# A change to a kernel

A Trainium2 kernel in raw Bass. Each change is traced through the code before it is run; then its result is given, and at the end why.

## The inputs

From the reference program:

~~~python
D_MODEL = 1024
BATCH = 1
SEQ = 256
DEPTH = 2
CHUNK = 64
HEAD_DIM = 64
N_Q_HEADS = D_MODEL // HEAD_DIM
GQA_GROUP = 8
N_KV_HEADS = N_Q_HEADS // GQA_GROUP
WINDOW = 128
WIN_CHUNKS = WINDOW // CHUNK
ROPE_THETA = 10000.0
CONV_CHANNELS = D_MODEL
CONV_WIDTH = 31
D_FF = 2816
FFN_CONV_WIDTH = 3
EPS = 1e-5
NEG_INF = -1e30
ATTN_W = N_Q_HEADS * HEAD_DIM
KV_W = N_KV_HEADS * HEAD_DIM
IN_PROJ = ATTN_W + 2 * KV_W + 2 * CONV_CHANNELS + 2 * D_MODEL
SPLITS = (ATTN_W, ATTN_W + KV_W, ATTN_W + 2 * KV_W, ATTN_W + 2 * KV_W + 2 * CONV_CHANNELS)
kernel_name = 'hybrid_swa_sink_conformer_conv_convffn'
_drawn_inputs = setup_inputs
def setup_inputs(seed: int = 0) -> dict:
    key = jax.random.key(seed)
    ks = jax.random.split(key, 20)
    f32 = jnp.float32
    def nrm(k, shape, scale):
        return jax.random.normal(k, shape, f32) * scale
    x = jax.random.normal(ks[0], (BATCH, SEQ, D_MODEL), f32)
    stream_offset = jax.random.randint(ks[1], (BATCH,), 0, 64, dtype=jnp.int32) * CHUNK
    positions = stream_offset[:, None] + jnp.arange(SEQ, dtype=jnp.int32)[None, :]
    return {
        'x': x,
        'positions': positions,
        'attn_norm_g': 1.0 + nrm(ks[2], (DEPTH, D_MODEL), 0.02),
        'w_in': nrm(ks[3], (DEPTH, D_MODEL, IN_PROJ), D_MODEL ** -0.5),
        'attn_sinks': nrm(ks[4], (DEPTH, N_Q_HEADS), 0.5),
        'w_attn_o': nrm(ks[5], (DEPTH, ATTN_W, D_MODEL), ATTN_W ** -0.5),
        'conv_dw_w': nrm(ks[6], (DEPTH, CONV_WIDTH, CONV_CHANNELS), CONV_WIDTH ** -0.5),
        'conv_dw_b': nrm(ks[7], (DEPTH, CONV_CHANNELS), 0.02),
        'conv_ln_g': 1.0 + nrm(ks[8], (DEPTH, CONV_CHANNELS), 0.02),
        'conv_ln_b': nrm(ks[9], (DEPTH, CONV_CHANNELS), 0.02),
        'w_conv_o': nrm(ks[10], (DEPTH, CONV_CHANNELS, D_MODEL), CONV_CHANNELS ** -0.5),
        'w_out': nrm(ks[11], (DEPTH, D_MODEL, D_MODEL), D_MODEL ** -0.5),
        'ffn_norm_g': 1.0 + nrm(ks[12], (DEPTH, D_MODEL), 0.02),
        'w_ffn_up': nrm(ks[13], (DEPTH, D_MODEL, 2 * D_FF), D_MODEL ** -0.5),
        'ffn_dw_w': nrm(ks[14], (DEPTH, FFN_CONV_WIDTH, 2 * D_FF), FFN_CONV_WIDTH ** -0.5),
        'ffn_dw_b': nrm(ks[15], (DEPTH, 2 * D_FF), 0.02),
        'w_ffn_down': nrm(ks[16], (DEPTH, D_FF, D_MODEL), D_FF ** -0.5),
        'final_norm_g': 1.0 + nrm(ks[17], (D_MODEL,), 0.02),
    }
def setup_inputs(seed=0):
    import zlib
    import numpy as np
    out = dict(_drawn_inputs(seed))
    spreads = {}
    factors = {'attn_norm_g': 4.548,
     'attn_sinks': 8.0,
     'conv_dw_b': 2.673,
     'conv_ln_g': 4.945,
     'conv_ln_b': 5.633,
     'ffn_norm_g': 2.891,
     'ffn_dw_b': 2.8,
     'final_norm_g': 2.871}
    for name, (base, spread) in spreads.items():
        noise = np.random.default_rng([zlib.crc32(name.encode()), seed]).standard_normal(out[name].shape)
        drawn = base * np.exp(spread * noise) if base else spread * noise
        out[name] = __import__('jax').numpy.asarray(drawn.astype(out[name].dtype))
    for name, factor in factors.items():
        out[name] = (out[name] * factor).astype(out[name].dtype)
    return out
~~~

## The kernel

This version passes the check below. Parts that the changes do not touch are left out, as marked.

~~~python
import concourse.bass as bass
from concourse import mybir
from contextlib import ExitStack
DEPTH, D_MODEL, SEQ = 2, 1024, 256
CHUNK, HEAD_DIM, N_HEADS, N_KV = 64, 64, 16, 2
CONV_WIDTH, D_FF = 31, 2816
THETA, EPS = 10000.0, 1e-5
P = 128
NT = D_MODEL // P
T = SEQ
FT = D_FF // P
N_CHUNKS = SEQ // CHUNK
N_PAIRS = N_HEADS // 2
GROUPS = N_CHUNKS * N_KV
GROUP_PAIRS = N_PAIRS // N_KV
BLOCKS = 16
UNIT = BLOCKS * P
RING = 3
U_GLU, U_KV, U_Q, U_GATE = 0, 8, 9, 13
U_AO, U_CO, U_OUT, U_FFN = 21, 25, 29, 33
FFN_STEPS = FT // 2
UNITS = U_FFN + 3 * FFN_STEPS
AHEAD = 2
PIECES = 4
# ... lines 25 to 30 stand in the diff
PA_SINK = PA_CW + NT * CONV_WIDTH
PA_FW = PA_SINK + N_PAIRS
NPAR = PA_FW + 2 * FT * 4
C_FREQ, C_EPS, C_HALFPI, C_GAIN, C_SWAP, C_ID = 0, 1, 2, 4, 20, 148
NCONST, NEARLY = 276, 20
TAPS = CONV_WIDTH
CONV_STEPS = TAPS * NT // 2
ROUNDING = 1.5 * 2.0 ** 23
PI_BELOW = 3.1415925
ANGLE_SCALES = (2 ** 20, 2 ** 10, 1)
TABLE_STEPS = 4 + 5 * len(ANGLE_SCALES)
def pi_parts(scale):
    import numpy as np
    rest, parts = np.float64(2 * np.pi * scale), []
    for _ in range(2):
        unit = 2.0 ** (np.floor(np.log2(rest)) - 11)
        parts.append(float(np.floor(rest / unit) * unit))
        rest = rest - parts[-1]
    return parts + [float(np.float32(rest))]
def hybrid_encoder(nc, x_in, pos_in, const_in, par_in, gf_in, w_in, y_out):
# ... lines 51 to 53 left out
    with ctx:
        def sb(name, shape, dt=f32):
            return ctx.enter_context(nc.sbuf_tensor(name, shape, dt))
        def pb(name):
            return ctx.enter_context(nc.psum_tensor(name, [P, 2, T], f32))
        def sem(name):
            return ctx.enter_context(nc.semaphore(name))
        raw = [sb(f"raw{s}", [P, UNIT]) for s in range(RING)]
        whi = [sb(f"whi{s}", [P, UNIT], f32r) for s in range(RING)]
        wlo = [sb(f"wlo{s}", [P, UNIT], f32r) for s in range(RING)]
        x = sb("x", [P, NT, T])
        hh, hl = sb("hh", [P, NT, T], f32r), sb("hl", [P, NT, T], f32r)
        oh, ol = sb("oh", [P, NT, T], f32r), sb("ol", [P, NT, T], f32r)
        uh, ul = sb("uh", [P, NT, T], f32r), sb("ul", [P, NT, T], f32r)
# ... lines 68 to 73 stand in the diff
        upad = sb("upad", [P, NT, CONV_WIDTH - 1 + T])
        cv = sb("cv", [P, NT, T])
        gate = sb("gate", [P, 2, NT, T])
        qk = sb("qk", [P, 4096])
        qr = qk[0:HEAD_DIM, :].rearrange("p (i c o t) -> p i c o t", i=N_PAIRS, c=N_CHUNKS, o=2)
        sq = qk[:, 0:2048].rearrange("p (n t) -> p n t", n=NT)
        h32 = qk[:, 2048:4096].rearrange("p (n t) -> p n t", n=NT)
        fbuf = qk[:, 2048:4096].rearrange("p (a n t) -> p a n t", a=2, n=4)
        kvraw = sb("kvraw", [P, 2, T])
        kr = sb("kr", [HEAD_DIM, N_KV, T])
        vwin = sb("vwin", [P, N_CHUNKS, P])
        probs = [sb(f"probs{i}", [P, GROUP_PAIRS, P]) for i in range(2)]
        probsT = [sb(f"probsT{i}", [P, GROUP_PAIRS, P]) for i in range(2)]
        top = sb("top", [P, GROUPS, GROUP_PAIRS, 2])
        less_top = sb("less_top", [P, GROUPS, GROUP_PAIRS, 2])
        mass = sb("mass", [P, GROUPS, GROUP_PAIRS, 2])
        whole, share = sb("whole", [P, GROUPS, GROUP_PAIRS]), sb("share", [P, GROUPS, GROUP_PAIRS])
        lnv, rstd = sb("lnv", [P, T]), sb("rstd", [P, T])
# ... lines 92 to 95 left out
        ang, aabs = sb("ang", [P, 2, P])[:, :, :], sb("aabs", [P, 2, P])[:, :, :]
        pu = [pb(f"pu{s}") for s in range(RING)]
        ps = [pb(f"ps{i}") for i in range(2)]
        pt, po, pc = pb("pt"), pb("po"), pb("pc")
        down = [ps[0], ps[1], pt, pc]
        swish = [pt, pc]
        outputs = po[:, 0, :].rearrange("p (b t) -> p b t", b=GROUP_PAIRS)
        raw_in = [sem(f"raw_in{s}") for s in range(RING)]
        piece_in = [[sem(f"piece_in{s}_{p}") for p in range(PIECES)] for s in range(RING)]
        hi_ready = [sem(f"hi_ready{s}") for s in range(RING)]
        lo_ready = [sem(f"lo_ready{s}") for s in range(RING)]
        unit_done = [sem(f"unit_done{s}") for s in range(RING)]
        x_in_s = [sem(f"x_in{p}") for p in range(NT // 2)]
        c_in, matrices_in, pos_s, gf_in_s = sem("const_in"), sem("matrices_in"), sem("pos_in"), sem("gf_in")
        par_in_s = [sem(f"par_in{l}") for l in range(DEPTH)]
# ... lines 111 to 116 stand in the diff
        kv_raw, q_raw, rot_done, rope_ab, rope_done = sem("kv_raw"), sem("q_raw"), sem("rot_done"), sem("rope_ab"), sem("rope_done")
        vt_done, v_ready = sem("vt_done"), sem("v_ready")
        s_done, mx_step, exp_done, den_step, p_ready = sem("s_done"), sem("mx_step"), sem("exp_done"), sem("den_step"), sem("p_ready")
        tr_done, pt_ready, pv_done, oh_ready, ol_ready = sem("tr_done"), sem("pt_ready"), sem("pv_done"), sem("oh_ready"), sem("ol_ready")
        xc_ready, t_ready, silu_ready, uh_ready, ul_ready = sem("xc_ready"), sem("t_ready"), sem("silu_ready"), sem("uh_ready"), sem("ul_ready")
        gate_ready, m_step = sem("gate_ready"), sem("m_step")
        down_zero, down_done, up_ready, f_conv0, f_tap, f_silu, f_ready, fh_ready, fl_ready = [
            sem(n) for n in ("down_zero", "down_done", "up_ready", "f_conv0", "f_tap", "f_silu", "f_ready", "fh_ready", "fl_ready")]
        y_ready, y_out_s = sem("y_ready"), sem("y_out")
        def uses(l, u):
            return l * USES + u // RING
        def finished(l, u):
            return uses(l, u) + 1
        def hi_count(n):
            return n + PIECES
        def lo_count(s, n):
            return n + POOL_PIECES[s]
        def result_read(l, u):
            if u < U_KV:
                return u_ready, l * NT + u + 1
            if u < U_GATE:
                return rope_ab, l * 10 + 2 * (u - U_KV) + 1
            if u < U_AO:
                return gate_ready, l * NT + u - U_GATE + 1
            if u < U_CO:
                return m_step, l * 12 + u - U_AO + 1
# ... lines 143 to 147 left out
        def _(sp):
            def load_unit(s, at):
                sp.dma_start(raw[s][:, :], w_in[at, :, :].rearrange("a p n -> p (a n)")).then_inc(raw_in[s], 16)
            def load_piece(s, p):
                at = slice(p * PIECE, (p + 1) * PIECE)
# ... lines 153 to 163 left out
            for r in range(1, DEPTH * USES):
                for s in range(RING):
                    sp.wait_ge(lo_ready[s], lo_count(s, r - 1))
                    if r == 1 and POOL_PIECES[s] < PIECES:
                        sp.wait_ge(late_low, PIECES - POOL_PIECES[s])
                    load_unit(s, slice(r * RING + s, r * RING + s + 1))
            for p in range(NT // 2):
                sp.wait_ge(y_ready, 2 * p + 2)
                sp.dma_start(y_out[:, 2 * p:2 * p + 2, :], h32[:, 2 * p:2 * p + 2, :]).then_inc(y_out_s, 16)
            sp.wait_ge(y_out_s, 16 * (NT // 2))
# ... lines 174 to 179 stand in the diff
                nc.gpsimd.tensor_tensor(wlo[s][:, :], raw[s][:, :], whi[s][:, :].bitcast(f32), ALU.subtract).then_inc(lo_ready[s], 1)
            for s in range(RING):
                for p in range(POOL_PIECES[s]):
                    at = slice(p * PIECE, (p + 1) * PIECE)
                    pool.wait_ge(hi_ready[s], p + 1)
                    nc.gpsimd.tensor_tensor(wlo[s][:, at], raw[s][:, at], whi[s][:, at].bitcast(f32), ALU.subtract).then_inc(lo_ready[s], 1)
            for l in range(DEPTH):
                if l > 0:
                    split_low(2, l * USES)
                for r in range(1, U_FFN // RING):
# ... lines 190 to 193 left out
                if l < DEPTH - 1:
# ... lines 195 to 197 left out
        def _(act):
            A = nc.scalar.activation
            act.dma_start(const[:, 0:NEARLY], const_in[:, 0:NEARLY]).then_inc(c_in, 16)
            def split_high(l, s, n):
                act.wait_ge(raw_in[s], (l * USES + n) * 16)
                act.wait_ge(unit_done[s], l * USES + n)
                A(whi[s][:, :], raw[s][:, :], ACT.Copy).then_inc(hi_ready[s], 1)
            def next_high(l, u):
                if u + RING < UNITS:
                    split_high(l, (u + RING) % RING, (u + RING) // RING)
            def high_piece(s, p):
                at = slice(p * PIECE, (p + 1) * PIECE)
                act.wait_ge(piece_in[s][p], 16)
                A(whi[s][:, at], raw[s][:, at], ACT.Copy).then_inc(hi_ready[s], 1)
            def load_roots():
                act.preload_act_table_set("natural_log_exp_and_others")
            def inverse_root(bank, stats, roots, out):
                act.wait_ge(stat_done, stats)
# ... lines 216 to 221 stand in the diff
                    last = A(uh[:, t, :], src[:, t % 2, :], ACT.Copy, scale=gain)
                last.then_inc(uh_ready, 1)
            def high_pair(high, ready, before, p, src):
                act.wait_ge(h32_ready, before + 2 * p + 2)
                A(high[:, 2 * p:2 * p + 2, :], src, ACT.Copy).then_inc(ready, 1)
            def square(p):
                A(sq[:, 2 * p:2 * p + 2, :], x[:, 2 * p:2 * p + 2, :], ACT.Square).then_inc(sq_ready, 1)
            load_roots()
# ... lines 230 to 239 left out
            inverse_root(po[:, 0, :], 1, 1, rstd[:, :])
            for p in range(NT // 2):
                if p < NT // 2 - 1:
                    high_piece(1, p + 1)
                high_pair(hh, hh_ready, 0, p, down[p][:, :, :])
# ... lines 245 to 248 left out
            for l in range(DEPTH):
                par = par_all[:, l * NPAR:(l + 1) * NPAR]
                if l > 0:
                    for p in range(NT // 2):
                        high_pair(hh, hh_ready, l * 2 * NT, p, down[p][:, :, :])
                    split_high(l, 2, 0)
                for i in range(NT):
                    u = U_GLU + i
# ... lines 257 to 262 left out
                    A(kvraw[:, i % 2, :], pu[u % RING][:, 1, :], ACT.Tanh, scale=0.5).then_inc(glu_tanh, 1)
                    if i == NT - 1 and l == 0:
                        act.wait_ge(table, TABLE_STEPS)
                        A(sin[:, :], ang, ACT.Sin).then_inc(act_table, 1)
                        A(cos[:, :], aabs, ACT.Sin, scale=-1.0, bias=const[:, C_HALFPI:C_HALFPI + 1]).then_inc(act_table, 1)
# ... lines 268 to 271 left out
                A(kvraw[:, 0, :], pu[u % RING][:, 0, :], ACT.Copy, scale=HEAD_DIM ** -0.5)
                A(kvraw[:, 1, :], pu[u % RING][:, 1, :], ACT.Copy).then_inc(kv_raw, 1)
                next_high(l, u)
                for i in range(4):
# ... lines 276 to 279 left out
                    A(qraw[i % 2], pu[u % RING][:, :, :], ACT.Copy).then_inc(q_raw, 1)
                    if i == 1:
                        act.wait_ge(vt_done, l + 1)
                        A(vwin[0:CHUNK, 0, :], po[0:CHUNK, 0, 0:P], ACT.Copy).then_inc(v_ready, 1)
                        A(vwin[:, 1:N_CHUNKS, :], po[:, :, :].rearrange("p a (b t) -> p (a b) t", t=P)[:, 1:N_CHUNKS, :], ACT.Copy).then_inc(v_ready, 1)
                    next_high(l, u)
                def evict_transposed(n):
                    act.wait_ge(tr_done, l * GROUPS + n + 1)
                    A(probsT[n % 2][:, :, :], pt[:, :, :].rearrange("p a (b t) -> p (a b) t", t=P), ACT.Copy).then_inc(pt_ready, 1)
                def high_of_o(n):
                    c, g = n % N_CHUNKS, n // N_CHUNKS
                    act.wait_ge(pv_done, l * GROUPS + n + 1)
                    A(oh[:, 4 * g:4 * g + 4, CHUNK * c:CHUNK * c + CHUNK], outputs, ACT.Copy).then_inc(oh_ready, 1)
                def exps(n):
                    keys = CHUNK if n % N_CHUNKS == 0 else P
                    g = n // N_CHUNKS
                    act.wait_ge(mx_step, (l * GROUPS + n) * 3 + 3)
                    scores = ps[n % 2][:, :, :].rearrange("p a (b t) -> p (a b) t", t=P)
                    A(mass[:, n, :, 0], mass[:, n, :, 0], ACT.Exp)
                    for j in range(GROUP_PAIRS):
                        last = A(probs[n % 2][:, j, 0:keys], scores[:, j, 0:keys], ACT.Exp,
                                 bias=less_top[:, n, j, 0:1], accum_out=mass[:, n, j, 1:2])
                    last.then_inc(exp_done, 1)
                def probabilities(n):
                    keys = CHUNK if n % N_CHUNKS == 0 else P
                    act.wait_ge(den_step, (l * GROUPS + n) * 2 + 2)
                    for j in range(GROUP_PAIRS):
                        pr = probs[n % 2][:, j, 0:keys]
                        last = A(pr, pr, ACT.Copy, scale=share[:, n, j:j + 1])
                    last.then_inc(p_ready, 1)
                for i in range(NT):
# ... lines 311 to 314 left out
                    if i >= 2:
                        high_of_o(i - 2)
                    probabilities(i)
                    if i == 4:
                        act.wait_ge(rope_done, l * 10 + 10)
                    act.wait_ge(unit_done[u % RING], finished(l, u))
                    A(gate[:, :, i, :], pu[u % RING][:, :, :], ACT.Tanh, scale=0.5).then_inc(gate_ready, 1)
                    next_high(l, u)
# ... lines 323 to 333 stand in the diff
                for p in range(NT // 2):
                    act.wait_ge(t_ready, l * 4 + p + 1)
                    if p >= 2:
                        act.wait_ge(ul_ready, l * 12 + 4 + p - 1)
                    for t in (2 * p, 2 * p + 1):
                        last = A(swish[p % 2][:, t % 2, :], cv[:, t, :], ACT.Silu, scale=par[:, PA_LG + t:PA_LG + t + 1],
                                 bias=par[:, PA_LB + t:PA_LB + t + 1])
                    last.then_inc(silu_ready, 1)
                next_high(l, U_AO + 3)
                for i in range(4):
                    act.wait_ge(m_step, l * 12 + 4 + 2 * i + 2)
                    A(hh[:, 2 * i:2 * i + 2, :], pu[(U_CO + i) % RING][:, :, :], ACT.Copy, scale=0.5).then_inc(hh_ready, 1)
                    next_high(l, U_CO + i)
                for i in range(4):
                    act.wait_ge(x_ready, l * 8 + i + 1)
# ... lines 349 to 354 stand in the diff
                    act.wait_ge(up_ready, k + 1)
                    if before is not None:
                        act.wait_ge(f_ready, before)
                    for half, col in ((0, gcol), (1, vcol)):
                        A(fbuf[:, ab, half, :], up[:, ab, half, :], ACT.Identity, scale=par[:, col + 2:col + 2 + 1],
                          bias=par[:, col + 3:col + 3 + 1]).then_inc(f_conv0, 1)
                    if split is not None:
                        split()
                    act.wait_ge(f_tap, k * 4 + 3)
                    A(fbuf[:, ab, 2, :], fbuf[:, ab, 0, :], ACT.Silu).then_inc(f_silu, 1)
                def hidden_high(k, ab, parity):
                    act.wait_ge(f_ready, k + 1)
                    A(fh[:, 2 * parity + ab, :], fbuf[:, ab, 3, :], ACT.Copy).then_inc(fh_ready, 1)
                base = l * FT
                hidden_tile(base, 0, PA_FW, PA_FW + FT * 4, None, lambda: next_high(l, U_FFN))
                hidden_high(base, 0, 0)
                hidden_tile(base + 1, 1, PA_FW + 4, PA_FW + FT * 4 + 4, None, lambda: next_high(l, U_FFN + 1))
                hidden_high(base + 1, 1, 0)
                def ffn_step(j, parity, last):
# ... lines 374 to 378 left out
                    hidden_tile(k + 1, 1, col + 4, col + FT * 4 + 4, k, None if last else lambda: split_high(l, 0, j + 12))
                    hidden_high(k + 1, 1, parity)
                    if not last:
# ... lines 382 to 385 left out
                ffn_step(FFN_STEPS - 2, 1, False)
                ffn_step(FFN_STEPS - 1, 0, True)
                if l < DEPTH - 1:
                    for s in range(AHEAD):
                        split_high(l, s, USES)
                load_roots()
                for i in range(4):
                    act.wait_ge(x_ready, l * 8 + 4 + i + 1)
# ... lines 394 to 399 stand in the diff
                        A(x[:, 2 * i:2 * i + 2, :], down[i][:, :, :], ACT.Copy).then_inc(x_kept, 1)
                inverse_root(po[:, 0, :], l * 4 + 5, l * 3 + 4, rstd[:, :])
        @block.vector
        def _(dve):
            V = nc.vector
            V.memset(vwin[CHUNK:P, 0, :], 0.0).then_inc(setup, 1)
            done = [0]
            def step(instruction):
# ... lines 408 to 416 left out
            def gained_low(l, p):
                dve.wait_ge(uh_ready, l * 12 + p + 1)
                for t in (2 * p, 2 * p + 1):
                    gain = const[:, C_GAIN + l * NT + t:C_GAIN + l * NT + t + 1]
                    last = V.scalar_tensor_tensor(ul[:, t, :], down[p][:, t % 2, :], gain, uh[:, t, :].bitcast(f32),
                                                  ALU.mult, ALU.subtract)
                last.then_inc(ul_ready, 1)
            def normalise(l):
                dve.wait_ge(rstd_ready, l * 3 + 1)
                def low(p):
                    dve.wait_ge(hh_ready, l * 8 + p + 1)
                    V.tensor_tensor(hl[:, 2 * p:2 * p + 2, :], down[p][:, :, :],
                                    hh[:, 2 * p:2 * p + 2, :].bitcast(f32), ALU.subtract).then_inc(hl_ready, 1)
# ... lines 430 to 446 left out
            step(V.tensor_copy(pu[2][:, 0, :], pos_i))
            step(V.tensor_scalar(ang, pu[2][:, 0, :], const[:, C_FREQ:C_FREQ + 1], None, ALU.mult))
            angle_reduced(ANGLE_SCALES[0], pu[2][:, 0, :])
            for l in range(DEPTH):
                par = par_all[:, l * NPAR:(l + 1) * NPAR]
                normalise(l)
                if l == 0:
                    for p in range(POOL_PIECES[2], PIECES):
                        at = slice(p * PIECE, (p + 1) * PIECE)
                        dve.wait_ge(hi_ready[2], p + 1)
                        V.tensor_tensor(wlo[2][:, at], raw[2][:, at], whi[2][:, at].bitcast(f32), ALU.subtract).then_inc(late_low, 1)
                dve.wait_ge(unit_done[U_GLU % RING], finished(l, U_GLU))
                V.tensor_tensor(pu[U_GLU % RING][:, :, :], pu[U_GLU % RING][:, :, :],
# ... lines 460 to 469 left out
                def glu(i):
                    u = U_GLU + i
                    dve.wait_ge(glu_tanh, l * NT + i + 1)
                    V.scalar_tensor_tensor(upad[:, i, CONV_WIDTH - 1:], kvraw[:, i % 2, :], 1.0, pu[u % RING][:, 0, :],
                                           ALU.add, ALU.mult).then_inc(u_ready, 1)
                def conv(first, last):
                    for n in range(first, last):
                        pair, k = n // TAPS, n % TAPS
                        for j in range(2):
                            t = 2 * pair + j
                            w = par[:, PA_CW + t * CONV_WIDTH + k:PA_CW + t * CONV_WIDTH + k + 1]
                            sums = pc[:, j, :]
                            if n:
                                dve.wait_ge(conv_step, l * 2 * CONV_STEPS + 2 * n + j - 1)
                            if k == 0:
                                dve.wait_ge(u_ready, l * NT + t + 1)
                                V.tensor_scalar(sums, upad[:, t, 0:T], w, par[:, PA_CB + t:PA_CB + t + 1], ALU.mult, ALU.add).then_inc(conv_step, 1)
                            else:
                                out = sums if k < TAPS - 1 else cv[:, t, :]
                                V.scalar_tensor_tensor(out, upad[:, t, k:k + T], w, sums, ALU.mult, ALU.add).then_inc(conv_step, 1)
                glu(0)
                if l == 0:
                    angle_reduced(ANGLE_SCALES[1], po[:, 1, :])
                    angle_reduced(ANGLE_SCALES[2], po[:, 1, :])
# ... lines 494 to 501 left out
                def rotate(n, src, tiles, scale, outs):
                    a, b = rope_a[:, 0:tiles, :], pt[:, 0:tiles, :]
                    c = cos[:, :].unsqueeze(1).to_broadcast([P, tiles, T])
                    s = sin[:, :].unsqueeze(1).to_broadcast([P, tiles, T])
                    if n:
                        dve.wait_ge(rope_done, l * 10 + 2 * n)
                    V.scalar_tensor_tensor(a, src, scale, c, ALU.mult, ALU.mult).then_inc(rope_ab, 1)
# ... lines 509 to 511 left out
                    for odd in range(2):
                        rows = slice(64 * odd, 64 * odd + 64)
                        split = [v[rows].rearrange("p n (c t) -> p n c t", c=N_CHUNKS) for v in (a, b)]
# ... lines 515 to 517 left out
                rotate(0, pu[U_KV % RING][:, 0:1, :], 1, HEAD_DIM ** -0.5, [kr[:, g:g + 1, :].rearrange("p n (c t) -> p n c t", c=N_CHUNKS) for g in range(N_KV)])
                conv(42, 47)
                for i in range(4):
                    dve.wait_ge(q_raw, l * 4 + i + 1)
                    rotate(1 + i, pu[(U_Q + i) % RING][:, :, :], 2, 1.0, [qr[:, 2 * i:2 * i + 2, :, odd, :] for odd in range(2)])
                    if i < 3:
                        conv(47 + 4 * i, 51 + 4 * i)
                def maxima(n):
                    keys = CHUNK if n % N_CHUNKS == 0 else P
                    scores = ps[n % 2][:, :, :].rearrange("p a (b t) -> p (a b) t", t=P)[:, :, 0:keys]
                    first = (l * GROUPS + n) * 3
                    dve.wait_ge(s_done, l * GROUPS + n + 1)
                    V.tensor_reduce(top[:, n, :, 0], scores, AX.X, ALU.max).then_inc(mx_step, 1)
                    dve.wait_ge(mx_step, first + 1)
                    V.tensor_reduce(less_top[:, n, :, 0], top[:, n, :, :], AX.X, ALU.max, negate=True).then_inc(mx_step, 1)
                    dve.wait_ge(mx_step, first + 2)
                    V.tensor_reduce(mass[:, n, :, 0], less_top[:, n, :, :], AX.X, ALU.add).then_inc(mx_step, 1)
                def denominators(n):
                    keys = CHUNK if n % N_CHUNKS == 0 else P
                    first = (l * GROUPS + n) * 2
                    dve.wait_ge(exp_done, l * GROUPS + n + 1)
                    V.tensor_reduce(whole[:, n, :], mass[:, n, :, :], AX.X, ALU.add).then_inc(den_step, 1)
                    dve.wait_ge(den_step, first + 1)
# ... lines 541 to 543 left out
                def low_of_o(n):
                    c, g = n % N_CHUNKS, n // N_CHUNKS
                    dve.wait_ge(oh_ready, l * GROUPS + n + 1)
                    at = (slice(0, P), slice(4 * g, 4 * g + 4), slice(CHUNK * c, CHUNK * c + CHUNK))
                    V.tensor_tensor(ol[at], outputs, oh[at].bitcast(f32), ALU.subtract).then_inc(ol_ready, 1)
                step_now = 59
                for i in range(GROUPS):
# ... lines 551 to 558 left out
                low_of_o(GROUPS - 2)
                low_of_o(GROUPS - 1)
                def merge_attention(i):
                    u = U_AO + i
# ... lines 563 to 565 left out
                    V.scalar_tensor_tensor(g0, g0, 1.0, pu[u % RING][:, :, :], ALU.add, ALU.mult).then_inc(m_step, 1)
# ... lines 567 to 569 left out
                dve.wait_ge(stat_done, l * 4 + 2)
                for p in range(NT // 2):
                    c2 = cv[:, 2 * p:2 * p + 2, :]
                    V.tensor_tensor(c2, c2, ps[0][:, 0, :].unsqueeze(1).to_broadcast([P, 2, T]), ALU.subtract).then_inc(xc_ready, 1)
                merge_attention(2)
                dve.wait_ge(rstd_ready, l * 3 + 2)
                for p in range(NT // 2):
                    c2 = cv[:, 2 * p:2 * p + 2, :]
                    dve.wait_ge(xc_ready, l * 4 + p + 1)
                    V.tensor_tensor(c2, c2, ps[1][:, 1, :].unsqueeze(1).to_broadcast([P, 2, T]), ALU.mult).then_inc(t_ready, 1)
                for p in range(NT // 2):
                    dve.wait_ge(silu_ready, l * 4 + p + 1)
                    V.tensor_copy(uh[:, 2 * p:2 * p + 2, :], swish[p % 2][:, :, :]).then_inc(uh_ready, 1)
                    dve.wait_ge(uh_ready, l * 12 + 4 + p + 1)
                    V.tensor_tensor(ul[:, 2 * p:2 * p + 2, :], swish[p % 2][:, :, :], uh[:, 2 * p:2 * p + 2, :].bitcast(f32),
# ... lines 585 to 587 left out
                for bank in down:
                    last = V.memset(bank[:, :, :], 0.0)
                last.then_inc(down_zero, 1)
                for i in range(4):
# ... lines 592 to 594 left out
                    y = pu[u % RING][:, :, :]
# ... lines 596 to 599 left out
                    V.scalar_tensor_tensor(hl[:, 2 * i:2 * i + 2, :], y, 0.5, hh[:, 2 * i:2 * i + 2, :].bitcast(f32),
# ... lines 601 to 604 left out
                def input_low(p):
                    dve.wait_ge(uh_ready, l * 12 + 8 + p + 1)
                    V.tensor_tensor(ul[:, 2 * p:2 * p + 2, :], h32[:, 2 * p:2 * p + 2, :],
                                    uh[:, 2 * p:2 * p + 2, :].bitcast(f32), ALU.subtract).then_inc(ul_ready, 1)
                for i in range(4):
# ... lines 610 to 612 left out
                    V.tensor_tensor(x2, pu[u % RING][:, :, :], x2, ALU.add).then_inc(x_ready, 1)
# ... lines 614 to 620 left out
                def scale_up(s, ab, done_value):
                    dve.wait_ge(unit_done[s], done_value)
                    V.tensor_tensor(up[:, ab, :, :], pu[s][:, :, :], rstd[:, :].unsqueeze(1).to_broadcast([P, 2, T]),
                                    ALU.mult).then_inc(up_ready, 1)
                def hidden_tile(k, ab, gcol, vcol):
                    for m in range(4):
# ... lines 627 to 634 left out
                        last = V.scalar_tensor_tensor(acc, up[:, ab, half, 0:T - shift], par[:, col:col + 1], acc,
# ... lines 636 to 643 left out
                scale_up(0, 0, finished(l, U_FFN))
# ... lines 645 to 647 left out
                scale_up(1, 1, finished(l, U_FFN + 1))
                hidden_low(k0, 0, 0)
                hidden_tile(k0 + 1, 1, PA_FW + 4, PA_FW + FT * 4 + 4)
                def ffn_step(j, parity, last):
# ... lines 652 to 660 left out
                    if not last:
# ... lines 662 to 668 left out
                for i in range(4):
# ... lines 670 to 674 left out
                    if l < DEPTH - 1 and i:
                        gained_low(l + 1, i - 1)
                if l < DEPTH - 1:
                    gained_low(l + 1, 3)
            dve.wait_ge(rstd_ready, DEPTH * 3 + 1)
            dve.wait_ge(gf_in_s, 16)
            for t in range(NT):
                V.scalar_tensor_tensor(h32[:, t, :], down[t // 2][:, t % 2, :], gf[:, t:t + 1], rstd[:, :], ALU.mult, ALU.mult).then_inc(y_ready, 1)
        @block.tensor
        def _(pe):
            MM = nc.tensor.matmul
            def product(out, s, block, hi, lo, start, stop, accumulate=False):
                w = slice(block * P, block * P + P)
# ... lines 688 to 712 stand in the diff
                    for k in (2 * p, 2 * p + 1):
                        for m in range(2):
# ... lines 715 to 727 stand in the diff
                def parts_ready(high, high_before, low, low_before):
                    def ready(p):
                        pe.wait_ge(high, high_before + p + 1)
                        pe.wait_ge(low, low_before + p + 1)
                    return ready
                def swap_halves(n, src, tiles):
                    if n:
                        pe.wait_ge(rope_done, l * 10 + 2 * n)
                    MM(pt[:, 0:tiles, :], swap, src, start=True, stop=True).then_inc(rot_done, 1)
                def scores(n):
                    c, g = n % N_CHUNKS, n // N_CHUNKS
                    keys = slice(max(c - 1, 0) * CHUNK, (c + 1) * CHUNK)
                    pe.wait_ge(rope_done, l * 10 + (6 if g == 0 else 10))
                    if n >= 2:
                        pe.wait_ge(exp_done, l * GROUPS + n - 1)
                    bank = ps[n % 2][:, :, :].rearrange("p a (b t) -> p (a b) t", t=P)
                    for j in range(GROUP_PAIRS):
                        last = MM(bank[:, j, 0:keys.stop - keys.start], qr[:, GROUP_PAIRS * g + j, c, :, :],
                                  kr[:, g, keys], start=True, stop=True)
                    last.then_inc(s_done, 1)
                def transpose_probs(n):
                    pe.wait_ge(p_ready, l * GROUPS + n + 1)
                    pe.wait_ge(rope_done, l * 10 + 10)
                    if n:
                        pe.wait_ge(pt_ready, l * GROUPS + n)
                    bank = pt[:, :, :].rearrange("p a (b t) -> p (a b) t", t=P)
                    for j in range(GROUP_PAIRS):
                        last = nc.tensor.transpose(bank[:, j, :], probs[n % 2][:, j, :], ident)
                    last.then_inc(tr_done, 1)
                def values(n):
                    c, g = n % N_CHUNKS, n // N_CHUNKS
                    pe.wait_ge(v_ready, l * 2 + 2)
                    pe.wait_ge(pt_ready, l * GROUPS + n + 1)
                    if n:
                        pe.wait_ge(ol_ready, l * GROUPS + n)
                    for odd in range(2):
                        rows, queries = slice(64 * odd, 64 * odd + 64), slice(CHUNK * odd, CHUNK * odd + CHUNK)
# ... lines 765 to 776 stand in the diff
                        piece_ready(U_GLU, p)
                    elif p == 0:
                        pe.wait_ge(hi_ready[U_GLU], hi_count(l * USES))
                        pe.wait_ge(lo_ready[U_GLU], lo_count(U_GLU, l * USES))
                    pe.wait_ge(uh_ready, l * 12 + p + 1)
                    pe.wait_ge(ul_ready, l * 12 + p + 1)
                def second_parts(p):
                    if l == 0:
                        piece_ready(U_GLU + 1, p)
                    elif p == 0:
                        pe.wait_ge(hi_ready[U_GLU + 1], hi_count(l * USES))
                        pe.wait_ge(lo_ready[U_GLU + 1], lo_count(U_GLU + 1, l * USES))
                    h_ready(p)
                def piece_ready(s, p):
                    pe.wait_ge(hi_ready[s], p + 1)
                    if p < POOL_PIECES[s]:
# ... lines 793 to 804 stand in the diff
                    pe.wait_ge(matrices_in, 16)
                standard(U_KV, hh, hl)
                standard(U_Q, hh, hl)
                pe.wait_ge(kv_raw, l + 1)
                swap_halves(0, kvraw[:, 0:1, :], 1)
                windows = po[:, :, :].rearrange("p a (b t) -> p (a b) t", t=P)
                for c in range(1, N_CHUNKS):
                    nc.tensor.transpose(windows[:, c, :], kvraw[:, 1, CHUNK * (c - 1):CHUNK * (c + 1)], ident)
                nc.tensor.transpose(windows[0:CHUNK, 0, :], kvraw[:, 1, 0:CHUNK], ident).then_inc(vt_done, 1)
                for i in range(4):
                    if i < 3:
                        standard(U_Q + 1 + i, hh, hl)
                    else:
                        scores(0)
                        standard(U_GATE, hh, hl)
# ... lines 820 to 822 left out
                def group_half(i, group):
                    s, n = (U_AO + i) % RING, uses(l, U_AO + i)
                    if group == 0:
                        pe.wait_ge(*result_read(l, U_AO + i - RING))
                        pe.wait_ge(hi_ready[s], hi_count(n))
                        pe.wait_ge(lo_ready[s], lo_count(s, n))
                        pe.wait_ge(oh_ready, l * GROUPS + N_CHUNKS)
                        pe.wait_ge(ol_ready, l * GROUPS + N_CHUNKS)
                    else:
                        pe.wait_ge(oh_ready, l * GROUPS + GROUPS)
                        pe.wait_ge(ol_ready, l * GROUPS + GROUPS)
                    for m in range(2):
                        for k in range(GROUP_PAIRS * group, GROUP_PAIRS * (group + 1)):
                            last = product(pu[s][:, m, :], s, 2 * k + m, oh[:, k, :], ol[:, k, :],
                                           k == 0 and m == 0, k == NT - 1, True)
                    if group == 1:
                        last.then_inc(unit_done[s], 1)
                for i in range(GROUPS):
                    if i + 1 < GROUPS:
                        standard(U_GATE + i + 1, hh, hl)
                    else:
                        group_half(0, 0)
                    transpose_probs(i)
                    if i:
                        values(i - 1)
                    if i + 2 < GROUPS:
# ... lines 849 to 862 stand in the diff
                    standard(U_CO + i, uh, ul, u_parts if i == 0 else None)
# ... lines 864 to 873 stand in the diff
                    for ab in range(2):
                        pe.wait_ge(fh_ready, k + ab + 1)
                        pe.wait_ge(fl_ready, k + ab + 1)
                        tile = 2 * parity + ab
                        for m in range(NT):
                            last = product(down[m // 2][:, m % 2, :], s, NT * ab + m, fh[:, tile, :], fl[:, tile, :], False, True, True)
                    last.then_inc(unit_done[s], 1)
                def ffn_step(j, parity):
# ... lines 882 to 884 left out
                    unit(2, n + 10, uh, ul)
                    pe.wait_ge(up_ready, k)
                    unit(0, n + 11, uh, ul)
# ... lines 888 to 894 left out
                pe.wait_ge(lo_ready[2], lo_count(2, (l + 1) * USES - 1))
                pe.wait_ge(fh_ready, (l + 1) * FT)
                pe.wait_ge(fl_ready, (l + 1) * FT)
                for i in range(4):
                    for m in (2 * i, 2 * i + 1):
                        for ab in range(2):
                            last = product(down[i][:, m % 2, :], 2, NT * ab + m, fh[:, ab, :], fl[:, ab, :], False, True, True)
                    if i < 3:
# ... lines 903 to 913 stand in the diff
    from concourse.bass_utils import run_bass_kernel_spmd
    a = {n: np.ascontiguousarray(v) for n, v in inputs.items()}
    def columns(v):
        v = v.reshape(v.shape[:-1] + (v.shape[-1] // P, P))
        return np.moveaxis(v, -1, 0)
    layers = []
    units = np.zeros((DEPTH * UNITS, P, UNIT), np.float32)
    for l in range(DEPTH):
# ... lines 922 to 973 left out
~~~

## The check

Each version is built for the chip and then run in the instruction-level simulator with its race detector on. The run must end, and the outputs must be finite and agree with the reference within bounds. A version can fail by a data race, a semaphore race, a deadlock, NaN or inf, wrong values, a read of memory that it has not written, or a refusal by the build. The simulator fills memory that was never written with NaN and refuses most reads of bytes that still belong to an earlier tile.

## Change 1, to the kernel above

~~~diff
--- before.py
+++ after.py
@@ -25,6 +25,7 @@
 PIECE = UNIT // PIECES
 POOL_PIECES = (4, 4, 2)
 WARMUPS = 18
+QUARTER = P // 4
 USES = UNITS // RING
 PA_G, PA_CB, PA_LG, PA_LB, PA_FG = 0, 8, 16, 24, 32
 PA_CW = 40
@@ -68,6 +69,7 @@
         fh, fl = oh[:, 0:4, :], ol[:, 0:4, :]
         const = sb("const", [P, NCONST])
         ones = sb("ones", [P, P])
+        quarter = sb("quarter", [P, QUARTER])
         par_all = sb("par_all", [P, DEPTH * NPAR])
         gf = sb("gf", [P, NT])
         cos, sin = sb("cos", [P, T]), sb("sin", [P, T])
@@ -111,6 +113,7 @@
         copied, x_kept, glu_scaled, late_low = sem("copied"), sem("x_kept"), sem("glu_scaled"), sem("late_low")
         setup, table, act_table = sem("setup"), sem("table"), sem("act_table")
         par_ready, pad_zero = sem("par_ready"), sem("pad_zero")
+        quarters_done, quarters_kept = sem("quarters_done"), sem("quarters_kept")
         sq_ready, stat_done, ln_done, rstd_ready = sem("sq_ready"), sem("stat_done"), sem("ln_done"), sem("rstd_ready")
         h32_ready, hh_ready, hl_ready, x_ready = sem("h32_ready"), sem("hh_ready"), sem("hl_ready"), sem("x_ready")
         glu_tanh, u_ready, conv_step = sem("glu_tanh"), sem("u_ready"), sem("conv_step")
@@ -174,6 +177,7 @@
         @block.gpsimd
         def _(pool):
             nc.gpsimd.memset(ones[:, :], 1.0 / D_MODEL).then_inc(setup, 1)
+            nc.gpsimd.memset(quarter[:, :], 1.0 / QUARTER).then_inc(setup, 1)
             nc.gpsimd.memset(upad[:, :, 0:CONV_WIDTH - 1], 0.0).then_inc(pad_zero, 1)
             def split_low(s, n):
                 pool.wait_ge(hi_ready[s], hi_count(n))
@@ -216,6 +220,9 @@
                 A(lnv[:, :], bank, ACT.Ln, bias=const[:, C_EPS:C_EPS + 1]).then_inc(ln_done, 1)
                 act.wait_ge(ln_done, roots)
                 A(out, lnv[:, :], ACT.Exp, scale=-0.5).then_inc(rstd_ready, 1)
+            def keep_quarters(bank, n):
+                act.wait_ge(quarters_done, n)
+                A(lnv[:, :], bank, ACT.Copy).then_inc(quarters_kept, 1)
             def gained_high(l, p, src):
                 for t in (2 * p, 2 * p + 1):
                     gain = const[:, C_GAIN + l * NT + t:C_GAIN + l * NT + t + 1]
@@ -323,11 +330,13 @@
                 evict_transposed(GROUPS - 1)
                 high_of_o(GROUPS - 2)
                 high_of_o(GROUPS - 1)
+                keep_quarters(ps[0][:, 1, :], l * 4 + 1)
                 next_high(l, U_AO)
                 next_high(l, U_AO + 1)
                 for p in range(NT // 2):
                     act.wait_ge(xc_ready, l * 4 + p + 1)
                     A(sq[:, 2 * p:2 * p + 2, :], cv[:, 2 * p:2 * p + 2, :], ACT.Square).then_inc(sq_ready, 1)
+                keep_quarters(ps[1][:, 1, :], l * 4 + 2)
                 next_high(l, U_AO + 2)
                 load_roots()
                 inverse_root(ps[1][:, 0, :], l * 4 + 3, l * 3 + 2, ps[1][:, 1, :])
@@ -349,6 +358,7 @@
                     A(sq[:, 2 * i:2 * i + 2, :], x[:, 2 * i:2 * i + 2, :], ACT.Square).then_inc(sq_ready, 1)
                     high_pair(uh, uh_ready, l * 2 * NT + NT, i, h32[:, 2 * i:2 * i + 2, :])
                     next_high(l, U_OUT + i)
+                keep_quarters(po[:, 1, :], l * 4 + 3)
                 load_roots()
                 inverse_root(po[:, 0, :], l * 4 + 4, l * 3 + 3, rstd[:, :])
                 def hidden_tile(k, ab, gcol, vcol, before=None, split=None):
@@ -394,6 +404,7 @@
                     A(sq[:, 2 * i:2 * i + 2, :], down[i][:, :, :], ACT.Square).then_inc(sq_ready, 1)
                     if l < DEPTH - 1:
                         gained_high(l + 1, i, down[i][:, :, :])
+                keep_quarters(po[:, 1, :], l * 4 + 4)
                 if l < DEPTH - 1:
                     for i in range(4):
                         act.wait_ge(ul_ready, (l + 1) * 12 + i + 1)
@@ -688,25 +699,36 @@
                 MM(out, whi[s][:, w], hi, start=start, stop=False, skip_group_check=accumulate)
                 MM(out, whi[s][:, w], lo, start=False, stop=False, skip_group_check=accumulate)
                 return MM(out, wlo[s][:, w], hi, start=False, stop=stop, skip_group_check=accumulate)
-            def unit(s, uses_before, hi, lo, ready=None, between=None):
+            def unit(s, uses_before, hi, lo, ready=None, between={}):
                 pe.wait_ge(hi_ready[s], hi_count(uses_before))
                 pe.wait_ge(lo_ready[s], lo_count(s, uses_before))
                 for m in range(2):
-                    if m == 1 and between is not None:
-                        between()
                     for k in range(NT):
+                        if (m, k) in between:
+                            between[m, k]()
                         if ready is not None and m == 0 and k % 2 == 0:
                             ready(k // 2)
                         last = product(pu[s][:, m, :], s, 2 * k + m, hi[:, k, :], lo[:, k, :], k == 0, k == NT - 1)
                 last.then_inc(unit_done[s], 1)
-            def sum_pair(bank, src, p, sem, value):
+            def sum_pair(bank, src, p, first, sem, value):
                 pe.wait_ge(sem, value)
                 for t in (2 * p, 2 * p + 1):
-                    last = MM(bank, ones[:, :], src[:, t, :], start=(t == 0), stop=(t == NT - 1), skip_group_check=True)
+                    last = MM(bank, ones[:, :], src[:, t, :], start=first and t == 2 * p, stop=(t == NT - 1), skip_group_check=True)
                 if p == NT // 2 - 1:
                     last.then_inc(stat_done, 1)
-                return last
-            pe.wait_ge(setup, 2)
+            def sum_quarters(bank, src, tiles, last_tiles, sem, value):
+                pe.wait_ge(sem, value)
+                for t in tiles:
+                    rows = slice(QUARTER * (t % 4), QUARTER * (t % 4) + QUARTER)
+                    last = MM(bank[rows, :], quarter[:, :], src[:, t, :], start=(t < 4), stop=True, skip_group_check=True)
+                if last_tiles:
+                    last.then_inc(quarters_done, 1)
+            def add_quarters(bank, n, first, last):
+                pe.wait_ge(quarters_kept, n)
+                total = MM(bank, ones[:, :], lnv[:, :], start=first, stop=last, skip_group_check=True)
+                if last:
+                    total.then_inc(stat_done, 1)
+            pe.wait_ge(setup, 3)
             def paired_unit(s, hi, lo, before, sums):
                 for p in range(NT // 2):
                     before(p)
@@ -715,13 +737,13 @@
                             last = product(pu[s][:, m, :], s, 2 * k + m, hi[:, k, :], lo[:, k, :], k == 0 and m == 0, k == NT - 1, True)
                     if p == NT // 2 - 1:
                         last.then_inc(unit_done[s], 1)
-                    for q in sums[p]:
-                        sum_pair(po[:, 0, :], sq, q, sq_ready, sums[4] + q + 1)
+                    if p in sums:
+                        sums[p]()
             for _ in range(WARMUPS):
                 MM(pu[1][:, 0, 0:P], ones[:, :], ones[:, :], start=True, stop=True)
             swap, ident = const[:, C_SWAP:C_SWAP + P], const[:, C_ID:C_ID + P]
             for l in range(DEPTH):
-                def standard(u, hi, lo, ready=None, between=None):
+                def standard(u, hi, lo, ready=None, between={}):
                     if u >= RING:
                         pe.wait_ge(*result_read(l, u - RING))
                     unit(u % RING, uses(l, u), hi, lo, ready, between)
@@ -765,12 +787,10 @@
                         last = MM(outputs[rows, :, :], vwin[:, c, HEAD_DIM * g:HEAD_DIM * g + HEAD_DIM],
                                   probsT[n % 2][:, :, queries], start=True, stop=True)
                     last.then_inc(pv_done, 1)
-                def mean_pair(p):
-                    if p == 0:
-                        pe.wait_ge(exp_done, l * GROUPS + GROUPS - 1)
-                    sum_pair(ps[0][:, 0, :], cv, p, conv_step, (l * (NT // 2) + p + 1) * 2 * TAPS)
-                def square_pair(p):
-                    sum_pair(ps[1][:, 0, :], sq, p, sq_ready, l * 12 + 4 + p + 1)
+                def convolved(p):
+                    return conv_step, (l * (NT // 2) + p + 1) * 2 * TAPS
+                def squared(n):
+                    return sq_ready, l * 12 + n
                 h_ready = parts_ready(hh_ready, l * 8, hl_ready, l * 8)
                 def first_parts(p):
                     if l == 0:
@@ -793,12 +813,22 @@
                         pe.wait_ge(lo_ready[s], p + 1)
                     else:
                         pe.wait_ge(late_low, p + 1 - POOL_PIECES[s])
-                paired_unit(U_GLU, uh, ul, first_parts, ((0,), (1, 2, 3), (), (), 0) if l == 0 else ((2,), (3,), (), (), l * 12))
-                paired_unit(U_GLU + 1, hh, hl, second_parts, ((), (), (), (), 0))
+                def first_sum():
+                    sum_pair(po[:, 0, :], sq, 0, True, *squared(1))
+                def first_rest():
+                    for p in range(1, NT // 2):
+                        sum_pair(po[:, 0, :], sq, p, False, *squared(p + 1))
+                def quarters_of_third():
+                    sum_quarters(po[:, 1, :], sq, range(4, 6), True, *squared(3))
+                def rest_of_sum():
+                    add_quarters(po[:, 0, :], l * 4, True, False)
+                    sum_pair(po[:, 0, :], sq, 3, False, *squared(4))
+                paired_unit(U_GLU, uh, ul, first_parts, {0: first_sum, 1: first_rest} if l == 0 else {0: quarters_of_third, 1: rest_of_sum})
+                paired_unit(U_GLU + 1, hh, hl, second_parts, {})
                 for i in range(2, NT):
                     if l == 0 and i == 2:
                         pe.wait_ge(table, 7)
-                        paired_unit(U_GLU + i, hh, hl, lambda p: piece_ready(U_GLU + 2, p), ((), (), (), (), 0))
+                        paired_unit(U_GLU + i, hh, hl, lambda p: piece_ready(U_GLU + 2, p), {})
                     else:
                         standard(U_GLU + i, hh, hl)
                 if l == 0:
@@ -849,14 +879,17 @@
                         scores(i + 2)
                 group_half(1, 0)
                 values(GROUPS - 1)
-                for p in range(3):
-                    mean_pair(p)
+                pe.wait_ge(exp_done, l * GROUPS + GROUPS - 1)
+                sum_quarters(ps[0][:, 1, :], cv, range(0, 4), False, *convolved(1))
+                sum_quarters(ps[0][:, 1, :], cv, range(4, 6), True, *convolved(2))
                 group_half(0, 1)
                 group_half(1, 1)
-                mean_pair(3)
-                standard(U_AO + 2, oh, ol)
-                for p in range(NT // 2):
-                    square_pair(p)
+                add_quarters(ps[0][:, 0, :], l * 4 + 1, True, False)
+                sum_pair(ps[0][:, 0, :], cv, 3, False, *convolved(3))
+                standard(U_AO + 2, oh, ol, None, {
+                    (1, 0): lambda: sum_quarters(ps[1][:, 1, :], sq, range(0, 4), False, *squared(6)),
+                    (1, 4): lambda: sum_quarters(ps[1][:, 1, :], sq, range(4, 8), True, *squared(8))})
+                add_quarters(ps[1][:, 0, :], l * 4 + 2, True, True)
                 standard(U_AO + 3, oh, ol)
                 u_parts = parts_ready(uh_ready, l * 12 + 4, ul_ready, l * 12 + 4)
                 for i in range(4):
@@ -864,10 +897,12 @@
                 merged = parts_ready(hh_ready, l * 8 + 4, hl_ready, l * 8 + 4)
                 for i in range(4):
                     standard(U_OUT + i, hh, hl, merged if i == 0 else None)
-                    if i >= 1:
-                        sum_pair(po[:, 0, :], sq, i - 1, sq_ready, l * 12 + 8 + i)
+                    if i == 2:
+                        sum_quarters(po[:, 1, :], sq, range(0, 4), False, *squared(10))
                 scaled = parts_ready(uh_ready, l * 12 + 8, ul_ready, l * 12 + 8)
-                standard(U_FFN, uh, ul, scaled, lambda: sum_pair(po[:, 0, :], sq, 3, sq_ready, l * 12 + 12))
+                standard(U_FFN, uh, ul, scaled, {
+                    (1, 0): lambda: sum_quarters(po[:, 1, :], sq, range(4, 8), True, *squared(12)),
+                    (1, 6): lambda: add_quarters(po[:, 0, :], l * 4 + 3, True, True)})
                 pe.wait_ge(down_zero, l + 1)
                 standard(U_FFN + 1, uh, ul)
                 def down_unit(s, k, parity):
@@ -903,11 +938,11 @@
                         last.then_inc(down_done, 1)
                     else:
                         last.then_inc(unit_done[2], 1)
-                    if i >= 2:
-                        sum_pair(po[:, 0, :], sq, i - 2, sq_ready, l * 12 + 12 + i - 1)
+                sum_quarters(po[:, 1, :], sq, range(0, 4), l == DEPTH - 1, *squared(14))
                 if l == DEPTH - 1:
-                    for p in (2, 3):
-                        sum_pair(po[:, 0, :], sq, p, sq_ready, l * 12 + 12 + p + 1)
+                    sum_pair(po[:, 0, :], sq, 2, True, *squared(15))
+                    add_quarters(po[:, 0, :], l * 4 + 4, False, False)
+                    sum_pair(po[:, 0, :], sq, 3, False, *squared(16))
 def kernel(**inputs):
     import numpy as np
     import concourse.bacc as bacc
~~~

### Trace

1. The hunks in order.
 - Constant `QUARTER = 32`.
 - SBUF `quarter` [128, 32], 128 bytes a partition.
 - Semaphores `quarters_done` and `quarters_kept`.
 - Pool: memset of `quarter` to 1/32, which increments `setup`.
 - Act: `keep_quarters` copies a PSUM half into `lnv`. It is called on `ps[0][:, 1, :]` (l*4+1), `ps[1][:, 1, :]` (l*4+2), `po[:, 1, :]` (l*4+3) and `po[:, 1, :]` (l*4+4).
 - PE: `unit` takes `between` as a dict. `sum_pair` gains `first`. New `sum_quarters` and `add_quarters`. `setup` wait becomes 3. `paired_unit` calls `sums[p]()`.
 - PE: `mean_pair` and `square_pair` give way to `convolved` and `squared`. The sum at the layer 0 to 1 boundary, the mean, the variance, the FFN norm and the last norm use quarters.

2. Arithmetic. Tile t puts (column sum)/32 on the 32 rows of quadrant t%4. `ones` is 1/1024, so `add_quarters` gives 32 * (1/32) * (sum of the four quarter sums)/1024. That equals the old mean contribution. Coverage at the layer 0 to 1 boundary: tiles 0..3, then 4,5 in quarters, then 6,7 by `sum_pair` 3. Mean: 0..3, 4,5, then pair 3. Variance and FFN norm: 0..3, 4..7. Last norm: 0..3 in quarters, pair 2, pair 3. All eight tiles are counted once each time.

3. Operands. The stationary `quarter` is [128, 32], the moving operand [128, 256], and the output is 32 partitions starting at 0, 32, 64 or 96. The Trainium skill's TensorE page allows an output start at each of those. `quarter` is written before `setup` reaches 3 (two Pool memsets and one Vector memset), and PE waits for 3. Legal and initialised.

4. Do the start flags clear live sums? A `pb` tensor is [128, 2, 256] fp32, 2 × 256 × 4 = 2048 bytes, so both halves share one bank. The Trainium skill's PSUM page says that a first matmul clears the bits of the whole bank over the quadrants written. Tiles 0..3 each start in their own quadrant, so none clears another's. Tiles 4..7 find their bits set. Half 0 starts only after half 1 is complete: `add_quarters(..., True, ...)` follows `quarters_kept`, and in the last norm `sum_pair(po[:, 0, :], sq, 2, True, ...)` follows the last quarter matmul. Across the layer boundary no matmul touches `po` between the 0..3 sum and `quarters_of_third`. Values hold.

5. Counts. `quarters_done`: layer 0 gives 1, 2, 3; layer 1's `quarters_of_third` gives 4, then 5, 6, 7, and the final sum with `l == DEPTH - 1` gives 8. Act waits for 1..4 and 5..8. `rest_of_sum` waits for `quarters_kept` 4 in layer 1; matches. `stat_done`: 1 from `first_rest`, then 2 (mean), 3 (variance), 4 (FFN), 5 (`rest_of_sum`), 6, 7, 8, and 9 from the last `sum_pair` 3. `inverse_root` waits 1, 3, 4, 5, 7, 8, 9; the Vector engine waits 2 and 6. Matches.

6. Are the data waits early? `convolved(1)` at layer 0 is 124, two pairs, tiles 0..3. `convolved(2)` is 186, tiles 4,5. `convolved(3)` is 248. `squared(6)` covers tiles 0..3 of the second squares, `squared(8)` all; 10, 12 and 14 likewise. In layer 1 `squared(3)` is 15, layer 0's third end-square. None early.

7. Deadlock? Mean: Act waits in `keep_quarters` before `next_high(l, U_AO)`, and that call waited for `U_AO` to finish, which already stood behind the third mean pair. Variance: quarters finish inside `U_AO + 2`, whose high half was split during the gate units; its squares need `xc_ready`, which needs the mean's `stat_done`, issued earlier. FFN: `next_high(l, U_OUT + 3)` needs only unit 32, and quarters finish within unit 33, whose inputs come before the keep. Boundary: Act waits for 4 after `split_high(l, s, ...)` or before it? The printed order is `split_high(l, 0, USES)`, the x squares with `gained_high(1, i)`, then the keep. PE's first part of `U_GLU` needs `uh_ready` 13 and `ul_ready` 13 with the slot 0 halves, all ahead of the keep. No cycle.

8. `lnv` reuse. The mean's `add_quarters` reads `lnv`; the next keep waits for a later PE `quarters_done`, and matmuls complete in program order. `Ln` overwrites `lnv` only after `stat_done`, which follows the matmul that reads it. An earlier `Exp` reading `lnv` precedes, by `rstd_ready` and its consumers, the sums that permit the next keep. Ordered.

9. Bank sharing between Act's keep and PE, site by site. Mean: after `quarters_done` PE runs `group_half(0, 1)` and `group_half(1, 1)` in `pu`, then waits for `quarters_kept` before `ps[0]`. Variance: `ps[1][:, 0, :]` is first touched after `quarters_kept`. FFN: between (1, 0) and (1, 6) PE writes only `pu[0]`; `add_quarters` waits. Boundary: `paired_unit` writes `pu[0]`, and `rest_of_sum` begins with the kept wait. All four are ordered.

10. The last norm differs. PE issues:
 `sum_quarters(po[:, 1, :], sq, range(0, 4), l == DEPTH - 1, *squared(14))`, which increments `quarters_done` to 8;
 `sum_pair(po[:, 0, :], sq, 2, True, *squared(15))`, which waits only for `sq_ready` 27;
 `add_quarters(po[:, 0, :], l * 4 + 4, False, False)`, the first to wait for `quarters_kept` 8.
 Act issues squares 25..28, then `keep_quarters(po[:, 1, :], 8)`, which reads `po[:, 1, :]` once `quarters_done` is 8. Is anything between the Act read and `sum_pair` 2? `sq_ready` 27 comes from square i = 2, ahead of the read, so it does not put the read first. `quarters_done` 8 comes before `sum_pair` 2, so it does not put the read last. Neither order is enforced.

11. Do they share a bank × quadrant? By step 4, `po[:, 0, :]` and `po[:, 1, :]` are bytes 0..1023 and 1024..2047 of one bank. `sum_pair` writes 128 partitions with `ones`, Act reads 128 partitions: all four quadrants. The Trainium skill's PSUM page makes a TensorE write against a ScalarE read in one bank × quadrant a collision even at disjoint columns. Overlap is also plausible in time: `quarters_done` releases Act just as PE goes on to two fp32 matmuls of 256 columns, with square 27 likely complete by then. The printed code serialises even two engines' reads of one bank elsewhere, as with the `ul_ready` wait before Act copies `down[i]` into `x`.

12. Weighing. Sums, counts, start flags, `lnv` reuse and waits close. One fault stays open: the final `sum_pair` 2 writes the bank of `po` while Act may read its other half, with no semaphore between. Bytes are disjoint, so values could survive if only bytes were compared, but the bank conflict belongs to the race check. Forecast: a data race on the bank of `po` in the last layer's final norm.

Verdict before the run: it fails with a data race (chance of passing: 14 in 100).

### Result

The version failed with a data race.

~~~text
PsumBankConflict: PSUM bank conflict (core 0): Activation READ(po) and the earlier PE WRITE(po) both use PSUM bank 6, partitions 0-31, and nothing orders them: the earlier instruction is PE instruction #6609 and engine Activation is only synchronized with PE instructions through #6607.
Prior Instruction I-11667 :  PE Matmult out=[dt.float32@po_set:[[512, 128], [1, 256]]] in=[dt.float32@qk_set+1280:[[4096, 128], [1, 256]], dt.float32@ones_set:[[128, 128], [1, 128]]] start_tensor_calc=False stop_tensor_calc=False tile_size=(128, 128) tile_position=(0, 0) 
Current Instruction I-1872 : ACT Activation wait:S[quarters_done]>=8 out=[dt.float32@lnv_set:[[256, 128], [1, 256]]] in=[dt.float32@po_set+256:[[512, 128], [1, 256]], 0, 1, 0] func=ActivationFunctionType.Copy  update:S[quarters_kept]++1
~~~

## Trying a fix

Steps 10 and 11 found it: Activation's `quarters_done` 8 read of `po` covers PE through #6607; #6609, tile 5 at `sq` offset 1280, belongs to `sum_pair` 2. The `quarters_kept` wait must precede it; `rest_of_sum` already has that order, so `add_quarters` goes first, with the start flag.

~~~diff
--- before.py
+++ after.py
@@ -941,6 +941,6 @@
                 sum_quarters(po[:, 1, :], sq, range(0, 4), l == DEPTH - 1, *squared(14))
                 if l == DEPTH - 1:
-                    sum_pair(po[:, 0, :], sq, 2, True, *squared(15))
-                    add_quarters(po[:, 0, :], l * 4 + 4, False, False)
+                    add_quarters(po[:, 0, :], l * 4 + 4, True, False)
+                    sum_pair(po[:, 0, :], sq, 2, False, *squared(15))
                     sum_pair(po[:, 0, :], sq, 3, False, *squared(16))
 def kernel(**inputs):
~~~

PE now waits for `quarters_kept` 8 before any write to half 0 of `po`. The start flag moves to the first of the five matmuls, so the sum is unchanged, and `stat_done` 9 still comes from pair 3. Act's keep needs only `quarters_done` 8 and its own squares, so no cycle appears. A hidden fault in the final output path, which the stopped run may not have reached, is a small risk. Chance of passing: 93 in 100.

The patched version passed the check.

The run confirms that the fault is gone in the simulator; the patched version was not run on a chip. The patch cures it with the order that `rest_of_sum` already uses. It gives up the overlap of `sum_pair` 2 with Act's copy, and the quarter sums stay. A bare wait for `quarters_kept` ahead of `sum_pair` 2 would give the same order.

## Why change 1 failed

The rule is in the Trainium skill's PSUM page: a TensorE write and a ScalarE read in one bank and quadrant collide even at disjoint columns. Before the change Act read the last norm's sum only in `inverse_root`, after `stat_done`, when PE had finished with the bank. For accesses that overlap in time on a chip, that page reports an error status and mostly wrong data for the reader.

The trace in hindsight. The forecast of the trace was right. Step 10 decided it, and step 11 supplied the bank rule.

The counts agree on recounting: `quarters_done` 1 to 8, `stat_done` 1 to 9, `convolved` 124, 186 and 248.

Step 7 rests partly on left-out Act and Vector lines for its claim of no cycle. The patched version keeps the same counts and moves one wait, so its run settles, for the simulator only, the doubts over values, start flags, `lnv` reuse and deadlock in steps 2 to 9. The exception is step 4's start flag on `sum_pair` 2 in the last norm: `add_quarters` now carries it.

To carry over. When a PE sum is split so that another engine copies out a partial result, check that every later matmul into that PSUM bank on the partition quadrants that the copy reads, the other half of the bank included, is ordered with the copy: after it, or before it where the copy waits for that matmul. A wait for the matmul's own inputs gives neither order by itself where those inputs are produced ahead of the copy.
